# Moving the first late modulation projection into the last head pair's level loop, with its own PSUM rows

A Trainium2 kernel in raw Bass, reviewed for correctness before it was run.

## The reference

~~~python
import jax, jax.numpy as jnp
from jax import lax
import numpy as np
D_MODEL = 1024
BATCH = 1
SEQ = 512
DEPTH = 2
DEC_BATCH = 8
DEC_SEQ = 1
PAST_LEN = 2048
PAGE_SIZE = 128
N_A = DEPTH // 2
N_B = DEPTH - N_A
RWKV_HEAD = 64
RWKV_H = D_MODEL // RWKV_HEAD
DECAY_LORA = 64
AAA_LORA = 64
N_MIX = 6
GN_EPS = 64e-5
MLA_H = 8
QK_NOPE = 128
QK_ROPE = 64
V_HEAD = 128
Q_LORA = 384
KV_LORA = 256
ROPE_THETA = 10000.0
ATTN_SCALE = (QK_NOPE + QK_ROPE) ** -0.5
Q_BLOCK = 128
EPS = 1e-6
kernel_name = "yoco_rwkv7_mla_step"
def rmsnorm(x, g):
    xf = x.astype(jnp.float32)
    y = xf * lax.rsqrt(jnp.mean(xf * xf, axis=-1, keepdims=True) + EPS)
    return (y * g.astype(jnp.float32)).astype(x.dtype)
def rope(x, pos):
    half = x.shape[-1] // 2
    inv = ROPE_THETA ** (-jnp.arange(half, dtype=jnp.float32) / half)
    ang = pos.astype(jnp.float32)[:, None] * inv[None, :]
    cos, sin = jnp.cos(ang)[:, None, :], jnp.sin(ang)[:, None, :]
    x1 = x[..., :half].astype(jnp.float32)
    x2 = x[..., half:].astype(jnp.float32)
    return jnp.concatenate([x1 * cos - x2 * sin, x1 * sin + x2 * cos], axis=-1).astype(x.dtype)
def rwkv7_time_mix(h, h_prev, S0, mu, w_in, w0, w1, w2, a0, a1, a2, k_k, k_a, r_k, gn_w, gn_b, w_out):
    B, T, D = h.shape
    f32 = jnp.float32
    xx = jnp.concatenate([h_prev[:, None, :].astype(h.dtype), h[:, :-1]], axis=1) - h
    xm = h[:, :, None, :] + xx[:, :, None, :] * mu
    proj = jnp.einsum('btmd,mde->btme', xm[:, :, :4], w_in)
    r, k, v, g = proj[:, :, 0], proj[:, :, 1], proj[:, :, 2], proj[:, :, 3]
    xw, xa = xm[:, :, 4], xm[:, :, 5]
    w_log = -jax.nn.softplus(-(w0 + jnp.tanh(xw @ w1) @ w2).astype(f32)) - 0.5
    decay = jnp.exp(-jnp.exp(w_log))
    a = jax.nn.sigmoid((a0 + (xa @ a1) @ a2).astype(f32))
    heads = lambda t: t.astype(f32).reshape(B, T, RWKV_H, RWKV_HEAD)
    kk = heads(k * k_k)
    kk = kk / jnp.maximum(jnp.sqrt(jnp.sum(kk * kk, axis=-1, keepdims=True)), 1e-12)
    k_mod = k.astype(f32) * (1.0 + (a - 1.0) * k_a.astype(f32))
    r_h, k_h, v_h, w_h, a_h = heads(r), heads(k_mod), heads(v), heads(decay), heads(a)
    seqs = tuple(jnp.moveaxis(t, 1, 0) for t in (r_h, w_h, k_h, v_h, kk, a_h))
    def step(S, inp):
        r_t, w_t, k_t, v_t, kk_t, a_t = inp
        sa = jnp.einsum('bhij,bhj->bhi', S, -kk_t)
        S = (S * w_t[:, :, None, :] + sa[..., None] * (kk_t * a_t)[:, :, None, :]
             + v_t[..., None] * k_t[:, :, None, :])
        return S, jnp.einsum('bhij,bhj->bhi', S, r_t)
    S_fin, ys = lax.scan(step, S0.astype(f32), seqs)
    y = jnp.moveaxis(ys, 0, 1)
    mean = jnp.mean(y, axis=-1, keepdims=True)
    var = jnp.mean(jnp.square(y - mean), axis=-1, keepdims=True)
    y = ((y - mean) * lax.rsqrt(var + GN_EPS)).reshape(B, T, D) * gn_w.astype(f32) + gn_b.astype(f32)
    bonus = jnp.sum(r_h * k_h * r_k.astype(f32), axis=-1, keepdims=True) * v_h
    y = (y + bonus.reshape(B, T, D)) * jax.nn.silu(g.astype(f32))
    return y.astype(h.dtype) @ w_out, S_fin.astype(S0.dtype), h[:, -1]
def shared_kv(x, c, pos, kv_ada_w, kv_ada_b, kv_norm, kv_w_a, kv_a_norm):
    shift, scale = jnp.split(c @ kv_ada_w + kv_ada_b, 2, axis=-1)
    h = rmsnorm(x, kv_norm) * (1.0 + scale[:, None, :]) + shift[:, None, :]
    kv = h @ kv_w_a
    c_kv = rmsnorm(kv[..., :KV_LORA], kv_a_norm)
    k_pe = rope(kv[..., None, KV_LORA:], pos)[:, :, 0]
    return c_kv, k_pe
def _attend_block(q_lat, q_pe, c_kv, k_pe, q_pos, k_pos):
    s = (jnp.einsum('bqhc,bkc->bhqk', q_lat, c_kv).astype(jnp.float32)
         + jnp.einsum('bqhr,bkr->bhqk', q_pe, k_pe).astype(jnp.float32)) * ATTN_SCALE
    s = jnp.where(k_pos[None, None, None, :] <= q_pos[None, None, :, None], s, -jnp.inf)
    p = jax.nn.softmax(s, axis=-1)
    return jnp.einsum('bhqk,bkc->bqhc', p.astype(c_kv.dtype), c_kv)
def mla_attend(q_lat, q_pe, c_kv, k_pe, q_pos, k_pos):
    B, T = q_lat.shape[0], q_lat.shape[1]
    if T <= Q_BLOCK or T % Q_BLOCK:
        return _attend_block(q_lat, q_pe, c_kv, k_pe, q_pos, k_pos)
    nb = T // Q_BLOCK
    split = lambda t: jnp.moveaxis(t.reshape(B, nb, Q_BLOCK, *t.shape[2:]), 1, 0)
    def blk(args):
        ql, qp, qpos = args
        return _attend_block(ql, qp, c_kv, k_pe, qpos, k_pos)
    out = lax.map(blk, (split(q_lat), split(q_pe), q_pos.reshape(nb, Q_BLOCK)))
    return jnp.moveaxis(out, 0, 1).reshape(B, T, MLA_H, KV_LORA)
def mla_mix(h, pos, c_kv, k_pe, k_pos, kv_w_b, w_in, q_norm, w_q, w_out):
    B, T, _ = h.shape
    qg = h @ w_in
    q_a, gate = qg[..., :Q_LORA], qg[..., Q_LORA:]
    q = jnp.einsum('btr,rhe->bthe', rmsnorm(q_a, q_norm), w_q)
    q_nope, q_pe = q[..., :QK_NOPE], rope(q[..., QK_NOPE:], pos)
    w_uk, w_uv = kv_w_b[..., :QK_NOPE], kv_w_b[..., QK_NOPE:]
    q_lat = jnp.einsum('bthn,chn->bthc', q_nope, w_uk)
    o_lat = mla_attend(q_lat, q_pe, c_kv, k_pe, pos, k_pos)
    o = jnp.einsum('bthc,chv->bthv', o_lat, w_uv).reshape(B, T, MLA_H * V_HEAD)
    return (o * jax.nn.silu(gate)) @ w_out
def trunk(x, c, pos, shift0, S0, past_ckv, past_kpe, layer_p, a_p, kv_p, kv_w_b, b_p):
    ada_w, ada_b, norm_pre, norm_post = layer_p
    new_S, new_shift = [], []
    c_kv = k_pe = keys = None
    for i in range(DEPTH):
        shift, scale, gate = jnp.split(c @ ada_w[i] + ada_b[i], 3, axis=-1)
        h = rmsnorm(x, norm_pre[i]) * (1.0 + scale[:, None, :]) + shift[:, None, :]
        if i < N_A:
            y, S_i, sh_i = rwkv7_time_mix(h, shift0[i], S0[i], *(p[i] for p in a_p))
            new_S.append(S_i)
            new_shift.append(sh_i)
        else:
            if keys is None:
                c_kv, k_pe = shared_kv(x, c, pos, *kv_p)
                if past_ckv is None:
                    keys = (c_kv, k_pe, pos)
                else:
                    k_pos = jnp.arange(past_ckv.shape[1] + x.shape[1], dtype=jnp.int32)
                    keys = (jnp.concatenate([past_ckv, c_kv], axis=1),
                            jnp.concatenate([past_kpe, k_pe], axis=1), k_pos)
            y = mla_mix(h, pos, keys[0], keys[1], keys[2], kv_w_b, *(p[i - N_A] for p in b_p))
        x = x + gate[:, None, :] * rmsnorm(y, norm_post[i])
    return x, jnp.stack(new_S), jnp.stack(new_shift), c_kv, k_pe
def setup_inputs(seed: int = 0) -> dict:
    key = jax.random.key(seed)
    ks = iter(jax.random.split(key, 64))
    def nrm(shape, scale=1.0):
        return jax.random.normal(next(ks), shape, jnp.float32) * scale
    D = D_MODEL
    n_pages = PAST_LEN // PAGE_SIZE
    n_used = DEC_BATCH * n_pages
    n_phys = n_used + n_used // 4
    page_table = jax.random.permutation(next(ks), n_phys)[:n_used].reshape(DEC_BATCH, n_pages).astype(jnp.int32)
    H, K = RWKV_H, RWKV_HEAD
    return {
        "x_prompt": nrm((BATCH, SEQ, D)),
        "x_sample": nrm((DEC_BATCH, DEC_SEQ, D)),
        "c_prompt": nrm((BATCH, D)),
        "c_sample": nrm((DEC_BATCH, D)),
        "state_wkv": nrm((N_A, DEC_BATCH, H, K, K), 0.3),
        "state_shift": nrm((N_A, DEC_BATCH, D)),
        "cache_kv_latent": nrm((n_phys, PAGE_SIZE, KV_LORA)),
        "cache_k_rope": nrm((n_phys, PAGE_SIZE, QK_ROPE)),
        "page_table": page_table,
        "ada_w": nrm((DEPTH, D, 3 * D), 0.5 * D ** -0.5),
        "ada_b": nrm((DEPTH, 3 * D), 0.02),
        "norm_pre": 1.0 + nrm((DEPTH, D), 0.02),
        "norm_post": 1.0 + nrm((DEPTH, D), 0.02),
        "a_mu": jax.random.uniform(next(ks), (N_A, N_MIX, D), jnp.float32),
        "a_w_in": nrm((N_A, 4, D, D), D ** -0.5),
        "a_w0": -2.0 + nrm((N_A, D), 0.5),
        "a_w1": nrm((N_A, D, DECAY_LORA), D ** -0.5),
        "a_w2": nrm((N_A, DECAY_LORA, D), 0.5 * DECAY_LORA ** -0.5),
        "a_a0": nrm((N_A, D), 0.3),
        "a_a1": nrm((N_A, D, AAA_LORA), D ** -0.5),
        "a_a2": nrm((N_A, AAA_LORA, D), 0.5 * AAA_LORA ** -0.5),
        "a_k_k": 0.85 + nrm((N_A, D), 0.02),
        "a_k_a": 1.0 + nrm((N_A, D), 0.02),
        "a_r_k": nrm((N_A, H, K), 0.1),
        "a_gn_w": 1.0 + nrm((N_A, D), 0.02),
        "a_gn_b": nrm((N_A, D), 0.02),
        "a_w_out": nrm((N_A, D, D), D ** -0.5),
        "kv_ada_w": nrm((D, 2 * D), 0.5 * D ** -0.5),
        "kv_ada_b": nrm((2 * D,), 0.02),
        "kv_norm": 1.0 + nrm((D,), 0.02),
        "kv_w_a": nrm((D, KV_LORA + QK_ROPE), D ** -0.5),
        "kv_a_norm": 1.0 + nrm((KV_LORA,), 0.02),
        "kv_w_b": nrm((KV_LORA, MLA_H, QK_NOPE + V_HEAD), KV_LORA ** -0.5),
        "b_w_in": nrm((N_B, D, Q_LORA + MLA_H * V_HEAD), D ** -0.5),
        "b_q_norm": 1.0 + nrm((N_B, Q_LORA), 0.02),
        "b_w_q": nrm((N_B, Q_LORA, MLA_H, QK_NOPE + QK_ROPE), Q_LORA ** -0.5),
        "b_w_out": nrm((N_B, MLA_H * V_HEAD, D), (MLA_H * V_HEAD) ** -0.5),
    }
def reference(x_prompt, x_sample, c_prompt, c_sample, state_wkv, state_shift, cache_kv_latent,
              cache_k_rope, page_table, ada_w, ada_b, norm_pre, norm_post, a_mu, a_w_in, a_w0,
              a_w1, a_w2, a_a0, a_a1, a_a2, a_k_k, a_k_a, a_r_k, a_gn_w, a_gn_b, a_w_out,
              kv_ada_w, kv_ada_b, kv_norm, kv_w_a, kv_a_norm, kv_w_b, b_w_in, b_q_norm, b_w_q,
              b_w_out):
    layer_p = (ada_w, ada_b, norm_pre, norm_post)
    a_p = (a_mu, a_w_in, a_w0, a_w1, a_w2, a_a0, a_a1, a_a2, a_k_k, a_k_a, a_r_k, a_gn_w, a_gn_b, a_w_out)
    kv_p = (kv_ada_w, kv_ada_b, kv_norm, kv_w_a, kv_a_norm)
    b_p = (b_w_in, b_q_norm, b_w_q, b_w_out)
    B, T, D = x_prompt.shape
    pos_p = jnp.arange(T, dtype=jnp.int32)
    shift0_p = jnp.zeros((N_A, B, D), x_prompt.dtype)
    S0_p = jnp.zeros((N_A, B, RWKV_H, RWKV_HEAD, RWKV_HEAD), x_prompt.dtype)
    y_prompt, wkv_p, shift_p, ckv_p, kpe_p = trunk(
        x_prompt, c_prompt, pos_p, shift0_p, S0_p, None, None, layer_p, a_p, kv_p, kv_w_b, b_p)
    DB, n_pages = page_table.shape
    past_len = n_pages * cache_kv_latent.shape[1]
    past_ckv = cache_kv_latent[page_table].reshape(DB, past_len, KV_LORA)
    past_kpe = cache_k_rope[page_table].reshape(DB, past_len, QK_ROPE)
    pos_s = past_len + jnp.arange(x_sample.shape[1], dtype=jnp.int32)
    y_sample, wkv_s, shift_s, ckv_s, kpe_s = trunk(
        x_sample, c_sample, pos_s, state_shift, state_wkv, past_ckv, past_kpe,
        layer_p, a_p, kv_p, kv_w_b, b_p)
    return (y_prompt, y_sample, wkv_p, shift_p, ckv_p, kpe_p, wkv_s, shift_s, ckv_s, kpe_s)
_drawn_inputs = setup_inputs
def setup_inputs(seed=0):
    import zlib
    import numpy as np
    out = dict(_drawn_inputs(seed))
    spreads = {}
    factors = {'norm_post': 4.63, 'a_gn_w': 6.062, 'a_gn_b': 6.429, 'kv_norm': 3.155, 'b_q_norm': 6.515}
    for name, (base, spread) in spreads.items():
        noise = np.random.default_rng([zlib.crc32(name.encode()), seed]).standard_normal(out[name].shape)
        drawn = base * np.exp(spread * noise) if base else spread * noise
        out[name] = __import__('jax').numpy.asarray(drawn.astype(out[name].dtype))
    for name, factor in factors.items():
        out[name] = (out[name] * factor).astype(out[name].dtype)
    return out
~~~

## The kernel before

This version passed the check below.

Parts that the change does not touch are left out, as marked.

~~~python
from contextlib import ExitStack
import numpy as np
import concourse.bass as bass
from concourse import mybir
F32 = mybir.dt.float32
I32 = mybir.dt.int32
ALU = mybir.AluOpType
ACT = mybir.ActivationFunctionType
AX_X = mybir.AxisListType.X
P = 128
D = 1024
KT = D // P
T = 512
NS = 8
N = T + NS
HALF = N // 2
HD = 64
PAIRS = D // P
C = 64
NCH = T // C
TT = T // P
BLK = 2 * TT
LEVELS = (2, 4, 8, 16, 32)
NLEV = len(LEVELS)
LORA = 64
GN_EPS = 64e-5
EPS = 1e-6
H = 8
NOPE = 128
ROPE = 64
QL = 384
QT = QL // P
KVL = 256
ROPE_THETA = 10000.0
SCALE = float(NOPE + ROPE) ** -0.5
PAGE = 128
NPAGES = 16
PAST = NPAGES * PAGE
NEG = -1e30
(V_PRE0, V_PRE1, V_POST0, V_POST1, V_MU, V_W0, V_A0, V_KK, V_KA, V_RK, V_GNW, V_GNB, V_KVN) = (
    0, 1, 2, 3, 4, 10, 11, 12, 13, 14, 15, 16, 17)
NVEC = 18
ADA_COLS = 512
ADA_GROUPS = 8 * D // ADA_COLS
ADA_MT = ADA_COLS // P
MOD_TILES = 8 * KT
M_SH0, M_SC0, M_G0, M_SH1, M_SC1, M_G1, M_SHK, M_SCK = (KT * i for i in range(8))
E05 = float(np.exp(np.float32(-0.5)))
ADA_FIRST = 4
ADA_PAIRS = PAIRS
U_R, U_K, U_W, U_A, U_V, U_SS, U_G, U_TV, U_BO, U_TB = range(10)
NUSE = 10
ARENA = 9580
def build(nc, d, o):
    ctx = ExitStack()
    with ctx:
        def sb(name, shape, dt=F32):
            return ctx.enter_context(nc.sbuf_tensor(name, shape, dt))
        def sem(name):
            return ctx.enter_context(nc.semaphore(name))
        ring = sb("ring", [P, 3, 4096])
        R0 = sb("R0", [P, KT, N])
        R1 = sb("R1", [P, KT, N])
        R2 = sb("R2", [P, KT, N])
        XM = sb("XM", [P, 4, KT, N])
        vecs = sb("vecs", [P, NVEC, KT])
        ident = sb("ident", [P, P])
        ones = sb("ones", [P, P])
        cT = sb("cT", [P, KT, 1 + NS])
        adab = sb("adab", [P, MOD_TILES])
        mod = sb("mod", [P, MOD_TILES, 1 + NS])
# ... lines 72 to 74 left out
        def cutter(flat, size):
            used = [0]
            def cut(n):
                a = flat[:, used[0]:used[0] + n]
                used[0] += n
                assert used[0] <= size, (used[0], size)
                return a
            return cut
        cutA = cutter(arena, ARENA)
        cutX = cutter(ring[:, 2, :], 4096)
        cut0 = cutter(R0[:, :, :].rearrange("p a b -> p (a b)"), KT * N)
        cut2 = cutter(R2[:, :, :].rearrange("p a b -> p (a b)"), KT * N)
# ... lines 87 to 99 left out
        SS = [cutA(P) for _ in range(2)]
        Sout = rhs
        AR = [cutA(2 * T).rearrange("p (c a t) -> p c a t", c=NCH, a=2) for _ in range(2)]
        Vx = [cutA(TT * 192).rearrange("p (c x) -> p c x", c=TT) for _ in range(2)]
        BK = [cutA(2 * T).rearrange("p (a c j) -> p a c j", a=2, c=TT) for _ in range(2)]
        pc = cutA(2 * NCH).rearrange("p (s c) -> p s c", s=2)
        MM = cutX(BLK * 256).rearrange("p (b q t) -> p b q t", b=BLK, q=4)
# ... lines 107 to 117 left out
        Bt, Kt_ = cutA(T), cutA(T)
        arow = [ring[0:9, 2, 2048 + 512 * i:2560 + 512 * i] for i in range(2)]
        yc = Zt.rearrange("p b t -> p (b t)")
        ysq = Tm.rearrange("p b t -> p (b t)")
        lora1 = ring[:, 2, 0:KT * P].rearrange("p (k e) -> p k e", k=KT)
        shin = ring[:, 2, KT * P:KT * P + KT * NS].rearrange("p (k n) -> p k n", k=KT)
        shout = ring[:, 2, 1200:1200 + KT * (1 + NS)].rearrange("p (k n) -> p k n", k=KT)
        pj = ctx.enter_context(nc.psum_tensor("pj", [P, 2, 2, 512], F32))
        bk = ctx.enter_context(nc.psum_tensor("bk", [P, 4, 512], F32))
        pjs = [pj[:, s, :, 0:HALF] for s in range(2)]
        def two(ap):
            return ap.rearrange("p (a n) -> p a n", a=2)
        Sd = XM[:, 0, :, :].rearrange("p k n -> p (k n)")[:, 0:HD * HD].rearrange("p (i j) -> p i j", i=HD)
        Wd1 = XM[:, 1, :, :].rearrange("p k n -> p (k n)")[:, 0:HD * HD].rearrange("p (i j) -> p i j", i=HD)
        Wd2 = XM[:, 2, :, :].rearrange("p k n -> p (k n)")[:, 0:HD * HD].rearrange("p (i j) -> p i j", i=HD)
        Y = XM[:, 3, :, :]
        GATE = XM[:, 3, :, :]
        HN = XM[:, 1, :, :]
        HK = XM[:, 2, :, :]
        H1 = XM[:, 0, :, :]
        SQ = R2[:, :, :]
        QN = XM[:, 2, :, :]
        R2g = R2[:, :, :].rearrange("p a b -> p (a b)")
        QP = R2g[:, 0:4 * N].rearrange("p (i n) -> p i n", i=4)
        UV = R2g[:, 4 * N:4 * N + 2048].rearrange("p (a e) -> p a e", a=2)
        KN = XM[:, 1, :, :].rearrange("p k n -> p (k n)")[:, 0:H * T].rearrange("p (h t) -> p h t", h=H)
        VN = XM[:, 0, :, :].rearrange("p k n -> p (k n)")[:, 0:TT * D].rearrange("p (t e) -> p t e", t=TT)
        OG = QN
# ... lines 146 to 169 left out
        PN = rtmp[:, 0:T]
# ... lines 171 to 180 left out
        orow = shared[0:NS, 1680:1680 + 512]
        laterow = shared[0:9, 2192:2192 + 512]
        R1g = R1[:, :, :].rearrange("p a b -> p (a b)")
        CKg = [R1g[:, 0:4096], ring[:, 1, :], ring[:, 0, :]]
        CRg = [ring[:, 2, i * 1024:(i + 1) * 1024] for i in range(3)]
        CK = [x.rearrange("p (t c) -> p t c", t=NPAGES) for x in CKg]
        CR = [x.rearrange("p (t c) -> p t c", t=NPAGES) for x in CRg]
        qag = qa.rearrange("p a n -> p (a n)")
        KC = [x.rearrange("p (a k) -> p a k", a=2) for x in (ring[:, 2, 3072:4096], qag[:, 0:1024])]
        KR = [decbuf[:, :, :, :].rearrange("p a b c -> p (a b c)")[0:ROPE], qag[0:ROPE, 1024:1536]]
        WO = [ring[:, 0, :], R1g[:, 0:4096]]
# ... lines 192 to 243 left out
        s_xr = sem("x_loaded_again")
        s_w = [sem(f"weights_loaded{i}") for i in range(3)]
        s_wu = sem("weights_used")
        s_adb = sem("later_ada_tiles_stored")
        s_dt = sem("decode_factors_turned")
# ... lines 249 to 261 left out
        s_odt = sem("output_rows_turned")
        s_lr = sem("late_ada_rows_stored")
        s_lt = sem("late_ada_rows_turned")
        s_oa = sem("output_tile_stored")
# ... lines 266 to 290 left out
        s_bw = [sem("b_w_out_loaded0"), sem("b_w_out_loaded1")]
        s_sm = sem("attention_scores_done")
        s_sd1 = sem("attention_row_max")
        s_sa1 = sem("attention_exp_done")
        s_sd2 = sem("attention_rows_scaled")
        s_pt1 = sem("attention_rows_turned")
        s_pa1 = sem("attention_rows_turned_stored")
        s_po = sem("attention_output_done")
        s_pog = sem("attention_output_gated")
        s_kt = sem("cache_tiles_turned")
        s_kta = sem("cache_tiles_turned_by_act")
        s_ktd = sem("cache_tiles_turned_by_dve")
        s_ds = sem("decode_scores_done")
        s_dse = sem("decode_scores_stored")
        s_dsd = sem("decode_row_max")
        s_dsa = sem("decode_exp_done")
        s_dpt = sem("decode_weights_turned")
        s_dpa = sem("decode_weights_stored")
        s_dv = sem("decode_values_done")
        s_dvs = sem("decode_values_scaled")
        s_dot = sem("decode_values_turned")
        s_dvd = sem("decode_latent_ready")
        s_qpd = sem("decode_q_rope_moved")
        s_ckr = sem("decode_new_row_moved")
        s_do = sem("decode_output_done")
        s_y = sem("result_stored")
        LATE = ADA_FIRST + ADA_PAIRS
        stream = [("ada", LATE), ("w_out", 0), ("w_out", 1), ("ada", LATE + 1), ("ada", LATE + 2), ("ada", LATE + 3),
                  ("b_w_in", 0), ("b_w_in", 1), ("b_w_in", 2), ("kv_w_a", 0), ("w_q", 0), ("w_q", 1), ("uk", 0)]
        SI = {key: n for n, key in enumerate(stream)}
        NADA = ADA_GROUPS - LATE
        SPL = 4
        NQ_O, NQ_R, NQ_A = 0, KT + 1, 2 * KT + 1
        NQ_O1 = NQ_A + QT
        B_Q, B_PE, B_K, B_V, B_L = 11, 19, 27, 35, 43
        def rope_slot(u):
            return pjs[u % 2] if (u - 8) // 2 % 2 == 0 else bk[:, 2 * (u % 2):2 * (u % 2) + 2, 0:HALF]
        NSTEP = TT * H
        def scored(n):
            return 5 * (n // TT) + n % TT + 1
        def used(n):
            name, g = stream[n]
            if name == "ada":
                return s_wu, g - LATE + 1
            return {"w_out": (s_om, KT) if g else (s_ow, 1), "kv_w_a": (s_kvm, 5), "b_w_in": (s_bm, QT + 4 * g),
                    "w_q": (s_bm, B_K if g else B_PE), "uk": (s_bm, B_L + 1)}[name]
        block = ctx.enter_context(nc.Block())
        def counter(eng, own):
            count = {}
            def mark(ins, s=None):
                s = own if s is None else s
                count[id(s)] = count.get(id(s), 0) + 1
                ins.then_inc(s, 1)
                return s, count[id(s)]
            def then(ins, s=None):
                eng.wait_ge(*mark(ins, s))
            return then, mark
        def store_state(sp, m):
            sp.wait_ge(s_Soa, m + 1)
            for h in range(2):
                sp.dma_start(o["wkv_p"][2 * m + h], Sout[h * HD:(h + 1) * HD, h * HD:(h + 1) * HD]).then_inc(s_Sst, 16)
        @block.sync
        def _(sp):
            for name, dst in (("cT", cT[:, :, :]), ("ident", ident[:, :]), ("ones", ones[:, :]),
                              ("vecs", vecs[:, :, :]), ("adab", adab[:, :])):
                sp.dma_start(dst, d[name]).then_inc(s_const, 16)
            for g in range(ADA_FIRST):
                if g == 1:
                    sp.dma_start(R0[:, :, :], d["xT"]).then_inc(s_x, 16)
                if g >= 2:
                    sp.wait_ge(s_ada_mm, g - 1)
                sp.dma_start(ring[:, g % 2, :], d["ada"][g]).then_inc(s_ada[g % 2], 16)
            def pair_weights(m):
                sp.dma_start(ring[:, m % 2, :], d["w_in"][m]).then_inc(s_pw[m % 2], 16)
                sp.dma_start(lora2[:, m % 2, :], d["lora2"][m]).then_inc(s_pw[m % 2], 16)
            def ada_group(j):
                sp.dma_start(ring[:, j % 2, :], d["ada"][ADA_FIRST + j]).then_inc(s_adl[j % 2], 16)
            def load(n):
                name, g = stream[n]
                src = d[name][g]
                sp.dma_start(ring[:, n % 3, 0:src.shape[1]], src).then_inc(s_w[n % 3], 16)
            for m in range(2):
                sp.wait_ge(s_ada_mm, ADA_FIRST - 1 + m)
# ... lines 374 to 419 left out
        def _(act):
            then, mark = counter(act, s_act)
            A = nc.scalar.activation
# ... lines 423 to 518 left out
                mark(A(yc, bk[:, 2, :], ACT.Identity), s_gna)
                act.wait_ge(s_ada_mm, ADA_FIRST + m + 1)
                mark(A(adarow, pj[0:9, 0, 1, :], ACT.Identity), s_adr)
                act.wait_ge(s_So, m + 1)
                mark(A(Sout, bk[:, 3, 0:P], ACT.Identity), s_Soa)
                act.wait_ge(s_gnd, m + 1)
                mark(A(ysq, yc, ACT.Square), s_gna)
                act.wait_ge(s_gnp, 2 * m + 2)
                then(A(ysq, bk[:, 1, :], ACT.Ln, scale=1.0 / HD, bias=GN_EPS))
                mark(A(ysq, ysq, ACT.Exp, scale=-0.5), s_gna)
            for part in ("r", "k", "wa", "v", "kk", "cum", "g", "tv", "tb"):
                prep(0, part)
            for m in range(PAIRS):
                more = m + 1 < PAIRS
                if more:
                    for part in ("r", "k", "wa", "v"):
                        prep(m + 1, part)
                for ch in range(NCH):
                    scan(m, ch)
                    if more and ch == 1:
                        prep(m + 1, "kk")
                    if more and ch == 2:
                        prep(m + 1, "cum")
                    if more and ch == 3:
                        prep(m + 1, "g")
                    if more and ch == 6:
                        prep(m + 1, "tv")
                norm(m)
                if more:
                    prep(m + 1, "tb")
            act.wait_ge(s_yT, PAIRS)
            act.wait_ge(s_pp, 3 * PAIRS)
            act.wait_ge(s_Sst, 32 * PAIRS)
            def ada_rows(i):
                act.wait_ge(s_wu, i + 1)
                mark(A(laterow, bk[0:9, 0, :], ACT.Identity), s_lr)
            def ada_tiles(i):
                act.wait_ge(s_lt, i + 1)
                for t in range(ADA_MT):
                    n = ADA_MT * (LATE + i) + t
                    mark(A(mod[:, n, :], bk[:, 1, 9 * t:9 * t + 9], ACT.Identity, bias=adab[:, n:n + 1]), s_adb)
            act.wait_ge(s_dt, 1)
            mark(A(dturn[0:HD, 0:4, :], pj[0:HD, 0, 0, :].rearrange("p (q j) -> p q j", q=4), ACT.Identity))
            then(A(dturn[0:HD, 4:6, :], pj[0:HD, 0, 1, 0:256].rearrange("p (q j) -> p q j", q=2), ACT.Identity), s_dta)
            for hp in range(2):
                act.dma_start(dq[hp * HD:(hp + 1) * HD], dturn[0:HD, :, hp * HD:(hp + 1) * HD]).then_inc(s_dq, 16)
            def out_tile(layer, t):
                act.wait_ge(s_om, KT * layer + t + 1)
                if t < SPL:
                    ps, sq, y = pj[:, t % 2, 0, :], SQ[:, t, 0:T], Y[:, t, 0:T]
                else:
                    ps, sq, y = pjs[t % 2], two(SQ[:, t, :]), two(Y[:, t, :])
                mark(A(sq, ps, ACT.Square), s_nq)
                mark(A(y, ps, ACT.Identity), s_oa)
            def out_rows(layer):
                act.wait_ge(s_ow, layer + 1)
                mark(A(orow, bk[0:NS, 3, :], ACT.Identity), s_owa)
            def out_rows_turned(layer):
                act.wait_ge(s_odt, layer + 1)
                ps = bk[:, 3, 0:SPL * NS].rearrange("p (t s) -> p t s", t=SPL)
                mark(A(Y[:, 0:SPL, T:N], ps, ACT.Identity))
                mark(A(SQ[:, 0:SPL, T:N], ps, ACT.Square), s_nq)
            nn = [0]
            def rstd(x):
                nn[0] += 1
                act.wait_ge(s_nd, nn[0])
                then(A(x, x, ACT.Ln))
                mark(A(x, x, ACT.Exp, scale=-0.5), s_na)
            ada_rows(0)
            out_tile(0, 0)
            ada_tiles(0)
# ... lines 590 to 618 left out
            for t in range(QT + KT):
                act.wait_ge(s_bm, t + 1)
                if t < QT:
                    mark(A(two(SQ[:, t, :]), pjs[t % 2], ACT.Square), s_nq)
                    mark(A(two(qa[:, t, :]), pjs[t % 2], ACT.Identity), s_ba)
                else:
                    g = GATE[:, t - QT, :]
                    then(A(two(g), pjs[t % 2], ACT.Exp, scale=-1.0))
# ... lines 627 to 631 left out
            for t in range(5):
                n = P if t < TT else NS
                act.wait_ge(s_kvm, t + 1)
                then(A(rtmp[0:n, 0:KVL], bk[0:n, t % 2, 0:KVL], ACT.Square, accum_out=kss[0:n, 0:1]), s_kva)
# ... lines 636 to 705 left out
        def _(pe):
# ... lines 707 to 715 left out
            for g in range(ADA_FIRST):
                pe.wait_ge(s_ada[g % 2], 16 * (g // 2 + 1))
                if g >= 2:
                    pe.wait_ge(s_adr, g - 1)
                w = ring[:, g % 2, :].rearrange("p (k e) -> p k e", k=KT)
                for k in range(KT):
                    last = mm(bk[0:9, g % 2, :], cT[:, k, :], w[:, k, :], start=(k == 0), stop=(k == KT - 1))
                last.then_inc(s_ada_mm, 1)
                if g >= 1:
# ... lines 725 to 734 left out
            for e in range(2):
# ... lines 736 to 740 left out
                last.then_inc(s_hid, 1)
            def project(m, e, k0=0, k1=KT):
                s = e % 2
                if k0 == 0:
                    if m == 0:
                        if e == 3:
                            pe.wait_ge(s_xmp, 1)
                        else:
                            pe.wait_ge(s_xm, (4, 5, 3)[e])
                    if e == 0:
# ... lines 751 to 753 left out
                        if m >= 1:
                            pe.wait_ge(s_ra, 7 * m - 1)
                        else:
                            pe.wait_ge(s_hida, 2)
                    if e == 1 and m >= 1:
# ... lines 759 to 761 left out
                    if e == 3:
                        pe.wait_ge(s_ra, 7 * m + 4)
                w = ring[:, m % 2, :].rearrange("p (e k c) -> p e k c", e=4, k=KT)
                for k in range(k0, k1):
                    for a in range(2):
                        last = mm(pj[:, s, a, 0:HALF], w[:, e, k, :], XM[:, e, k, a * HALF:(a + 1) * HALF],
                                  start=(k == 0), stop=(k == KT - 1))
                if k1 == KT:
                    last.then_inc(s_pjm, 1)
            def lora(m, e):
# ... lines 772 to 780 left out
            def head_sums(m, which):
                if which == 0:
                    pe.wait_ge(s_ra, 7 * m + 5)
                else:
                    pe.wait_ge(s_pd, 5 * m + 3)
                    pe.wait_ge(s_rd, 3 * m + 2)
                x = sqk if which == 0 else tmb
                for a in range(2):
                    last = mm(pj[:, which, a, 0:HALF], bones, x[:, a * HALF:(a + 1) * HALF], start=True, stop=True)
# ... lines 790 to 802 left out
            def chunk_products(m, half):
                v = m % 2
                if half == 1:
                    pe.wait_ge(s_pd, 5 * m + 4)
                    if m >= 1:
                        pe.wait_ge(s_gna, 3 * m - 2)
                        pe.wait_ge(s_Soa, m)
                elif m >= 1:
                    pe.wait_ge(s_gna, 3 * m)
                for h in range(2):
# ... lines 813 to 831 left out
            def blocks(out, lhsT, rhs_):
                for b in range(BLK):
                    for cp in range(2):
                        r = slice(cp * C, (cp + 1) * C)
                        last = mm(bk[r, out, b * C:(b + 1) * C], lhsT[r, b, :], rhs_[r, b, :], start=True, stop=True)
                return last
            def level_z(m, l):
                pe.wait_ge(s_Te, (NLEV + 1) * m + l + 1)
# ... lines 840 to 845 left out
            def ada_slice(m, k):
                if k == 0:
                    pe.wait_ge(s_adl[m % 2], 16 * (m // 2 + 1))
                    pe.wait_ge(s_rd, 3 * m + 4 if m + 1 < PAIRS else 3 * m + 3)
                    pe.wait_ge(s_ada_out, ADA_FIRST + m)
                w = ring[:, m % 2, :].rearrange("p (k e) -> p k e", k=KT)
                last = mm(pj[0:9, 0, 1, :], cT[:, k, :], w[:, k, :], start=(k == 0), stop=(k == KT - 1))
                if k == KT - 1:
                    last.then_inc(s_ada_mm, 1)
            def fill(m, ch, gap):
                if ch < 3 and m + 1 < PAIRS:
                    k = 2 + 2 * ch + gap
                    project(m + 1, 3, k, k + 1)
                k = 2 * (ch - 3) + gap if ch < 6 else ch
                if ch >= 3 and (ch < 6 or gap == 0):
                    ada_slice(m, k)
# ... lines 862 to 872 left out
                pe.wait_ge(s_Se, n + m + 1)
                if ch == 0:
                    pe.wait_ge(s_Te, (NLEV + 1) * (m + 1))
                mm(bk[pr, 3, 0:P], AR[v][:, ch, 0, :], SS[ch % 2], start=True, stop=False)
                for h in range(2):
                    last = mm(bk[pr, 3, h * HD:(h + 1) * HD], MM[pr, h * TT + t, 2, :],
                              Vx[v][pr, t, h * P:h * P + HD], start=False, stop=(h == 1))
                last.then_inc(s_sc, 1)
                fill(m, ch, 0)
                pe.wait_ge(s_sce, 2 * n + 1)
                for h in range(2):
                    last = mm(bk[pr, 0, h * HD:(h + 1) * HD], Tt[pr, h * TT + t, :], rhs[pr, h * HD:(h + 1) * HD],
                              start=True, stop=True)
                last.then_inc(s_sc, 1)
                fill(m, ch, 1)
                pe.wait_ge(s_sce, 2 * n + 2)
                mm(bk[:, 1, 0:P], BK[v][pr, 0, t, :], both(SAx[pr]), start=True, stop=False)
                mm(bk[:, 1, 0:P], BK[v][pr, 1, t, :], both(Vx[v][pr, t, :]), start=False, stop=True).then_inc(s_sc, 1)
                y = bk[:, 2, ch * C:(ch + 1) * C]
                mm(y, SS[ch % 2], AR[v][:, ch, 1, :], start=True, stop=False)
                for h in range(2):
                    mm(y, SAx[pr, h * HD:h * HD + P], MM[pr, h * TT + t, 1, :], start=False, stop=False)
                    last = mm(y, Vx[v][pr, t, h * HD:h * HD + P], MM[pr, h * TT + t, 3, :],
                              start=False, stop=(h == 1))
                last.then_inc(s_sc, 1)
            def norm(m):
                pe.wait_ge(s_gna, 3 * m + 1)
                mm(bk[:, 0, :], bones, yc, start=True, stop=True).then_inc(s_gnp, 1)
                ada_turn(m)
                pe.wait_ge(s_Se, (NCH + 1) * (m + 1))
                tr(bk[:, 3, 0:P], SS[0], ident[:, :]).then_inc(s_So, 1)
                if m + 1 < PAIRS:
                    chunk_products(m + 1, 1)
                pe.wait_ge(s_gna, 3 * m + 2)
                mm(bk[:, 1, :], bones, ysq, start=True, stop=True).then_inc(s_gnp, 1)
            pe.wait_ge(s_mask, 112)
            project(0, 0)
            project(0, 1)
            lora(0, 0)
            lora(0, 1)
            project(0, 2)
            head_sums(0, 0)
            project(0, 3)
            turn_v(0)
            head_sums(0, 1)
            chunk_products(0, 1)
            turn_bk(0)
            for m in range(PAIRS):
                more = m + 1 < PAIRS
                chunk_products(m, 0)
                if more:
                    project(m + 1, 0, 0, KT // 2)
                plain_products(m)
                if more:
                    project(m + 1, 0, KT // 2, KT)
                for l in range(NLEV):
                    level_z(m, l)
                    if more:
                        if l == 0:
                            project(m + 1, 1, 0, KT // 2)
                        if l == 1:
                            project(m + 1, 1, KT // 2, KT)
                            lora(m + 1, 0)
                        if l == 2:
                            lora(m + 1, 1)
                            project(m + 1, 2, 0, KT // 2)
                        if l == 3:
                            project(m + 1, 2, KT // 2, KT)
                        if l == 4:
                            project(m + 1, 3, 0, 2)
                    level_t(m, l)
                for ch in range(NCH):
                    scan(m, ch)
                    if more and ch == 0:
                        head_sums(m + 1, 0)
                    if more and ch == 4:
                        turn_v(m + 1)
                    if more and ch == 5:
                        head_sums(m + 1, 1)
                norm(m)
                if more:
                    turn_bk(m + 1)
            def arrived(n):
                pe.wait_ge(s_w[n % 3], 16 * (n // 3 + 1))
            pe.wait_ge(s_yT, PAIRS)
            pe.wait_ge(s_Soa, PAIRS)
            pe.wait_ge(s_pp, 3 * PAIRS)
            for q in range(6):
                last = tr(pj[0:HD, 0, q // 4, (q % 4) * P:(q % 4 + 1) * P], decbuf[:, q, :, :].rearrange("p m s -> p (m s)"),
                          ident[:, :])
            last.then_inc(s_dt, 1)
            def ada(i):
                n = SI[("ada", LATE + i)]
                arrived(n)
                pe.wait_ge(s_lr, i)
                w = ring[:, n % 3, :].rearrange("p (k e) -> p k e", k=KT)
                for k in range(KT):
                    last = mm(bk[0:9, 0, :], cT[:, k, :], w[:, k, :], start=(k == 0), stop=(k == KT - 1))
                last.then_inc(s_wu, 1)
            def ada_turn(i):
                pe.wait_ge(s_lr, i + 1)
                pe.wait_ge(s_adb, ADA_MT * i)
                for t in range(ADA_MT):
                    last = tr(bk[:, 1, 9 * t:9 * t + 9], laterow[:, t * P:(t + 1) * P], ident[0:9, 0:9])
                last.then_inc(s_lt, 1)
            def prompt_sum(src, k, last):
                return mm(bk[:, 2, :], ones[:, :], src[:, k, 0:T], start=(k == 0), stop=last)
            def decode_sum(src, k, last):
                return mm(bk[:, 3, 0:NS], ones[:, :], src[:, k, T:N], start=(k == 0), stop=last)
            def out_weights(layer, g):
                if layer == 0:
                    n = SI[("w_out", g)]
                    arrived(n)
                    w = ring[:, n % 3, :]
                else:
                    w = WO[g]
                    pe.wait_ge(s_bw[g], 16)
                return w.rearrange("p (k e) -> p k e", k=KT)
            def out_tile(layer, t, src):
                w = out_weights(layer, t // 4)[:, :, (t % 4) * P:(t % 4 + 1) * P]
                if t >= 2:
                    pe.wait_ge(s_oa, KT * layer + t - 1)
                if t < SPL:
                    for k in range(KT):
                        last = mm(pj[:, t % 2, 0, :], w[:, k, :], src[:, k, 0:T], start=(k == 0), stop=(k == KT - 1))
                else:
                    for k in range(KT):
                        for a in range(2):
                            last = mm(pj[:, t % 2, a, 0:HALF], w[:, k, :], src[:, k, a * HALF:(a + 1) * HALF],
                                      start=(k == 0), stop=(k == KT - 1))
                last.then_inc(s_om, 1)
            def out_rows(layer, src):
                w = out_weights(layer, 0)
                for k in range(KT):
                    last = mm(bk[0:NS, 3, :], src[:, k, T:N], w[:, k, :], start=(k == 0), stop=(k == KT - 1))
                last.then_inc(s_ow, 1)
            def turn_out_rows(layer):
                pe.wait_ge(s_owa, layer + 1)
                for t in range(SPL):
                    last = tr(bk[:, 3, t * NS:(t + 1) * NS], orow[:, t * P:(t + 1) * P], ident[0:NS, 0:NS])
                last.then_inc(s_odt, 1)
            def finish_sums(layer):
                pe.wait_ge(s_nq, (NQ_O, NQ_O1)[layer] + KT + 1)
                for t in range(KT):
                    decode_sum(SQ, t, t == KT - 1)
                pe.wait_ge(s_acc, (KT - 1) * (layer + 1))
                last = mm(bk[:, 2, :], ones[:, :], SQ[:, 0, 0:T], start=True, stop=True)
                last.then_inc(s_ns, 1)
            ada(0)
            pe.wait_ge(s_dta, 1)
            out_tile(0, 0, R1)
            ada_turn(0)
            for t in range(1, SPL):
                out_tile(0, t, R1)
            pe.wait_ge(s_ydm, 32)
            tr(pj[:, 1, 1, 0:HD], ydt[0:HD, :], ident[0:HD, 0:HD]).then_inc(s_ydt, 1)
            ada(1)
            pe.wait_ge(s_r1, 1)
            out_rows(0, R1)
            out_tile(0, SPL, R1)
            turn_out_rows(0)
            ada_turn(1)
            for t in range(SPL + 1, KT):
                out_tile(0, t, R1)
            finish_sums(0)
            pe.wait_ge(s_nd, 1)
            for k in range(KT):
                pe.wait_ge(s_nq, NQ_R + k + 1)
                prompt_sum(SQ, k, k == KT - 1)
                last = decode_sum(SQ, k, k == KT - 1)
            last.then_inc(s_ns, 1)
            for i in range(2, NADA):
                ada(i)
                ada_turn(i)
            pe.wait_ge(s_hh, 2)
            pe.wait_ge(s_hha, KT // 2)
            for t in range(QT + KT):
                g = 0 if t < QT else 1 + (t - QT) // 4
                n = SI[("b_w_in", g)]
                arrived(n)
                wid = 384 if g == 0 else 512
                e = t if g == 0 else (t - QT) % 4
                w = ring[:, n % 3, 0:KT * wid].rearrange("p (k e) -> p k e", k=KT)
                if 2 <= t < QT + 2:
                    pe.wait_ge(s_ba, t - 1)
# ... lines 1058 to 1064 left out
                if t == QT:
# ... lines 1066 to 1069 left out
                    last.then_inc(s_ns, 1)
            n = SI[("kv_w_a", 0)]
            arrived(n)
            kw = ring[:, n % 3, 0:KT * 384].rearrange("p (k e) -> p k e", k=KT)
            pe.wait_ge(s_hh, 3)
            def kv_turn(t):
                c = P if t < TT else NS
                pe.wait_ge(s_kvn, t + 1)
                pe.wait_ge(s_kvs, t)
# ... lines 1079 to 1082 left out
            for t in range(5):
                c = P if t < TT else NS
                if t >= 2:
                    pe.wait_ge(s_kvn, t - 1)
# ... lines 1087 to 1094 left out
            for u in range(16):
                n = SI[("w_q", u // 8)]
                arrived(n)
                w = ring[:, n % 3, 0:QT * D].rearrange("p (k e) -> p k e", k=QT)
                out = pjs[(B_Q + u) % 2] if u < 8 else rope_slot(u)
                if u < 2:
                    pe.wait_ge(s_bd, KT - 1 + u)
                elif u < 8:
                    pe.wait_ge(s_ba, B_Q + u - 1)
                elif u < 12:
                    pe.wait_ge(s_ba, B_PE)
                    pe.wait_ge(s_kvn, 5)
                    pe.wait_ge(s_kvs, 5)
                else:
                    pe.wait_ge(s_bd, KT + (u - 8) // 2 - 1)
                e = u if u < 8 else (u - 8) // 2 + 4 * (u % 2)
                for k in range(QT):
                    for a in range(2):
                        last = mm(out[:, a, :], w[:, k, e * P:(e + 1) * P], qa[:, k, a * HALF:(a + 1) * HALF],
                                  start=(k == 0), stop=(k == QT - 1))
                last.then_inc(s_bm, 1)
            n = SI[("uk", 0)]
            arrived(n)
            uk = ring[:, n % 3, 0:2048].rearrange("p (a e) -> p a e", a=2)
            ukT = ring[:, n % 3, 2048:4096].rearrange("p (h c) -> p h c", h=H)
            pe.wait_ge(s_bd, KT + 3)
            for h in range(H):
# ... lines 1122 to 1257 left out
        def _(pool):
            then, mark = counter(pool, s_pool)
            G = nc.gpsimd
# ... lines 1261 to 1305 left out
            def rows_of(s_):
                return bass.IndirectOffsetOnAxis(ap=pidx[:, s_:s_ + 1], axis=0)
            def gather_latents(s_):
                G.indirect_dma_start(CKg[s_ % 3], None, d["cache_c"], rows_of(s_)).then_inc(s_ck[s_ % 3], 16)
# ... lines 1310 to 1326 left out
        def _(dve):
            then, mark = counter(dve, s_dve)
            V = nc.vector
            dve.wait_ge(s_const, 80)
            def ada(g):
                dve.wait_ge(s_adt, g + 1)
                mark(V.tensor_tensor(mod[:, ADA_MT * g:ADA_MT * (g + 1), :],
                                     bk[:, 2 + g % 2, 0:36].rearrange("p (t n) -> p t n", n=9),
                                     adab[:, ADA_MT * g:ADA_MT * (g + 1)].unsqueeze(2).to_broadcast([P, ADA_MT, 9]),
                                     ALU.add), s_ada_out)
            ada(0)
            dve.wait_ge(s_ss, 1)
            then(V.tensor_scalar(two(stat), pjs[0], 1.0 / D, EPS, ALU.mult, ALU.add), s_ms)
# ... lines 1340 to 1342 left out
            for g in range(1, ADA_FIRST):
                ada(g)
            dve.wait_ge(s_ada_out, ADA_FIRST)
            then(V.tensor_scalar(A0[:, :, :], mod[:, M_SC0:M_SC0 + KT, :], 1.0, None, ALU.add))
# ... lines 1347 to 1370 left out
            def chunk(x):
                return x[:, 0:T].rearrange("p (c t) -> p c t", c=NCH)
            def prep(m, part):
                v = m % 2
# ... lines 1375 to 1421 left out
            def level_one(m):
# ... lines 1423 to 1427 left out
                for x, dst, a in ((MM[:, :, 0, :], Tt, 1), (Mab, Tm, 0)):
                    then(V.scalar_tensor_tensor(dst, x, -1.0, lv1[:, a, :].unsqueeze(1).to_broadcast([P, BLK, C]),
                                                ALU.mult, ALU.mult))
                    then(V.tensor_tensor(dst, dst, idb, ALU.add), s_Te if a else None)
            def level_z(m, l):
                dve.wait_ge(s_Z, NLEV * m + l + 1)
# ... lines 1434 to 1529 left out
            def mean(width):
# ... lines 1531 to 1533 left out
                then(V.tensor_scalar(st[:, T:N], bk[:, 3, 0:NS], 1.0 / width, EPS, ALU.mult, ALU.add), s_nd)
                return nn[0]
            all_k = lambda x: x.unsqueeze(1).to_broadcast([P, KT, N])
            b9 = lambda x: x.unsqueeze(2).to_broadcast([P, KT, 9])
# ... lines 1538 to 1582 left out
            for t in range(5):
                c = P if t < TT else NS
                ps = bk[0:c, t % 2, :]
                dve.wait_ge(s_kva, t + 1)
# ... lines 1587 to 1666 left out
def host_layout(i):
    f = np.float32
    def feat(a):
        a = np.asarray(a)
        lead = a.shape[:-1]
        a = a.reshape(*lead, KT, P)
        return np.moveaxis(a, -1, 0)
    def cols(a, width):
        k, n = a.shape
        return np.ascontiguousarray(a.reshape(k // P, P, n // width, width).transpose(2, 1, 0, 3))
    r = {}
    x = np.concatenate([i["x_prompt"][0], i["x_sample"][:, 0]], 0)
    r["xT"] = np.ascontiguousarray(x.T.reshape(KT, P, N).transpose(1, 0, 2))
    c = np.concatenate([i["c_prompt"], i["c_sample"]], 0)
    r["cT"] = np.ascontiguousarray(c.T.reshape(KT, P, 1 + NS).transpose(1, 0, 2))
    r["shiftT"] = np.ascontiguousarray(i["state_shift"][0].T.reshape(KT, P, NS).transpose(1, 0, 2))
    ada = np.concatenate([i["ada_w"][0], i["ada_w"][1], i["kv_ada_w"]], 1)
    r["ada"] = cols(ada, ADA_COLS).reshape(ADA_GROUPS, P, 4096)
    r["adab"] = np.ascontiguousarray(np.concatenate([i["ada_b"][0], i["ada_b"][1], i["kv_ada_b"]]).reshape(MOD_TILES, P).T)
    vs = [i["norm_pre"][0], i["norm_pre"][1], i["norm_post"][0], i["norm_post"][1], *i["a_mu"][0],
# ... lines 1687 to 1741 left out
    r["scanm"] = np.broadcast_to(np.where(np.arange(N) < T, np.arange(N) % C != 0, False).astype(f), (P, N)).copy()
    return r
OUTS = {"shift": (P, KT, 1 + NS), "wkv_p": (2 * PAIRS, HD, HD), "wkv_s": (P, HD, HD), "ckv": (N, KVL),
        "kpe": (N, ROPE), "y": (P, KT, N)}
def kernel(**inputs):
# ... lines 1747 to 1750 left out
    d = {k: nc.dram_tensor(f"in_{k}", a.shape, mybir.dt.from_np(a.dtype), kind="ExternalInput").ap()
         for k, a in arrays.items()}
    o = {k: nc.dram_tensor(f"out_{k}", s, F32, kind="ExternalOutput").ap() for k, s in OUTS.items()}
# ... lines 1754 to 1758 left out
    ckv, kpe = np.asarray(r["out_ckv"]), np.asarray(r["out_kpe"])
    return (y[None, 0:T], y[T:, None], np.asarray(r["out_wkv_p"])[None, None], sh[0][None, None],
            ckv[None, 0:T], kpe[None, 0:T], wkv_s, sh[1:][None], ckv[T:, None], kpe[T:, None])
~~~

## The change

The first late modulation group (`("ada", LATE)`) used to run as one block of eight matmuls after the scan. The change spreads those matmuls over levels 1 to 4 of the last pair, where no next pair's projections fill the tensor engine's gaps. Its nine output rows move to `pj[0:9, 1, 0, :]`, so the accumulation can stay open while the levels and the scan use the `bk` banks. The scalar engine picks the rows up through the same `late_rows` helper, and later groups keep `bk[0:9, 0, :]`.

~~~diff
--- before.py
+++ after.py
@@ -322,8 +322,10 @@
         SPL = 4
         NQ_O, NQ_R, NQ_A = 0, KT + 1, 2 * KT + 1
         NQ_O1 = NQ_A + QT
         B_Q, B_PE, B_K, B_V, B_L = 11, 19, 27, 35, 43
+        def late_rows(i):
+            return pj[0:9, 1, 0, :] if i == 0 else bk[0:9, 0, :]
         def rope_slot(u):
             return pjs[u % 2] if (u - 8) // 2 % 2 == 0 else bk[:, 2 * (u % 2):2 * (u % 2) + 2, 0:HALF]
         NSTEP = TT * H
         def scored(n):
@@ -550,9 +552,9 @@
             act.wait_ge(s_pp, 3 * PAIRS)
             act.wait_ge(s_Sst, 32 * PAIRS)
             def ada_rows(i):
                 act.wait_ge(s_wu, i + 1)
-                mark(A(laterow, bk[0:9, 0, :], ACT.Identity), s_lr)
+                mark(A(laterow, late_rows(i), ACT.Identity), s_lr)
             def ada_tiles(i):
                 act.wait_ge(s_lt, i + 1)
                 for t in range(ADA_MT):
                     n = ADA_MT * (LATE + i) + t
@@ -904,8 +906,19 @@
                 if m + 1 < PAIRS:
                     chunk_products(m + 1, 1)
                 pe.wait_ge(s_gna, 3 * m + 2)
                 mm(bk[:, 1, :], bones, ysq, start=True, stop=True).then_inc(s_gnp, 1)
+            def arrived(n):
+                pe.wait_ge(s_w[n % 3], 16 * (n // 3 + 1))
+            def late_ada(i, k0, k1):
+                n = SI[("ada", LATE + i)]
+                if k0 == 0:
+                    arrived(n)
+                w = ring[:, n % 3, :].rearrange("p (k e) -> p k e", k=KT)
+                for k in range(k0, k1):
+                    last = mm(late_rows(i), cT[:, k, :], w[:, k, :], start=(k == 0), stop=(k == KT - 1))
+                if k1 == KT:
+                    last.then_inc(s_wu, 1)
             pe.wait_ge(s_mask, 112)
             project(0, 0)
             project(0, 1)
             lora(0, 0)
@@ -939,8 +952,10 @@
                         if l == 3:
                             project(m + 1, 2, KT // 2, KT)
                         if l == 4:
                             project(m + 1, 3, 0, 2)
+                    elif l >= 1:
+                        late_ada(0, 2 * (l - 1), 2 * l)
                     level_t(m, l)
                 for ch in range(NCH):
                     scan(m, ch)
                     if more and ch == 0:
@@ -951,25 +966,18 @@
                         head_sums(m + 1, 1)
                 norm(m)
                 if more:
                     turn_bk(m + 1)
-            def arrived(n):
-                pe.wait_ge(s_w[n % 3], 16 * (n // 3 + 1))
             pe.wait_ge(s_yT, PAIRS)
             pe.wait_ge(s_Soa, PAIRS)
             pe.wait_ge(s_pp, 3 * PAIRS)
             for q in range(6):
                 last = tr(pj[0:HD, 0, q // 4, (q % 4) * P:(q % 4 + 1) * P], decbuf[:, q, :, :].rearrange("p m s -> p (m s)"),
                           ident[:, :])
             last.then_inc(s_dt, 1)
             def ada(i):
-                n = SI[("ada", LATE + i)]
-                arrived(n)
                 pe.wait_ge(s_lr, i)
-                w = ring[:, n % 3, :].rearrange("p (k e) -> p k e", k=KT)
-                for k in range(KT):
-                    last = mm(bk[0:9, 0, :], cT[:, k, :], w[:, k, :], start=(k == 0), stop=(k == KT - 1))
-                last.then_inc(s_wu, 1)
+                late_ada(i, 0, KT)
             def ada_turn(i):
                 pe.wait_ge(s_lr, i + 1)
                 pe.wait_ge(s_adb, ADA_MT * i)
                 for t in range(ADA_MT):
@@ -1017,9 +1025,8 @@
                     decode_sum(SQ, t, t == KT - 1)
                 pe.wait_ge(s_acc, (KT - 1) * (layer + 1))
                 last = mm(bk[:, 2, :], ones[:, :], SQ[:, 0, 0:T], start=True, stop=True)
                 last.then_inc(s_ns, 1)
-            ada(0)
             pe.wait_ge(s_dta, 1)
             out_tile(0, 0, R1)
             ada_turn(0)
             for t in range(1, SPL):
~~~

## The check

The check is the build for the chip, then a run in the instruction-level simulator with its race detector on. The run must end, and the outputs must be finite and agree with the reference within bounds. The ways it can end:

A. it passes
B. a data race: two accesses to the same memory (SBUF, PSUM or DRAM) that nothing orders, a PSUM bank conflict among them
C. a semaphore race: a wait that different increments can meet, or an increment or clear that is not ordered with a wait and can change what the wait sees
D. deadlock or hang: instructions wait on each other for ever, whether the build finds the cycle, the simulator stops, or the run times out
E. NaN or inf turns up in an output or on the way
F. wrong values: finite, but they differ from the reference by more than the check allows
G. a read of memory that was never written or still holds another tile's data, or an access out of bounds
H. the build refuses the kernel: no space, an operand or instruction that the hardware rules do not allow, or a check of the builder such as low-precision accumulation
I. the chip stops the program with an error

## The review, before the run

**Loop coverage.** `PAIRS` is 8, so `more` is false only at m = 7. The `elif l >= 1` then calls `late_ada(0, 2 * (l - 1), 2 * l)` for l = 1 to 4, which gives k ranges 0–2, 2–4, 4–6 and 6–8. Start falls on k = 0, stop on k = 7, and there is one `s_wu` increment. `arrived` and `late_ada` are defined before use. Safe.

**After the matmuls.** `ada_rows(0)` waits `s_wu >= 1` and reads the same `late_rows(0)`. The next write to bank (1,0) is `out_tile(0, 1)`. It follows `ada_turn(0)`, which waits `s_lr >= 1`. The decode turns and `out_tile(0, 0)` use slot 0. Safe.

**Open accumulation.** In pair 7 `fill` issues only `ada_slice`, into `pj[0:9, 0, 1, :]`. Levels and scan use `bk`. `ada_slice` waits on `s_ada_out`, which suggests that `ada_turn(m)` also lives in bank (0,1). No second start should reach bank (1,0).

**Semaphores.** `s_wu` still rises in order, because `ada(1)` waits `s_lr >= 1`. `load(3)` may now see `s_wu >= 1` sooner, but by then all eight matmuls have finished with `ring[:, 0, :]`. Safe.

**Weights.** Stream entry 0 goes to ring slot 0. Ada group 6 last used that slot, in pair 6. The load lines are withheld. If `load(0)` sits behind `store_state(7)`, which waits `s_Soa >= 8`, then `arrived(0)` in pair 7 is a cycle and the kernel hangs. A prefetch when slot 0 frees after pair 6 is more natural.

**The old contents of `pj[:, 1, 0, :]`.** This is the doubtful place.
- The visible waits let the use of each slot be worked out. `head_sums(m, 0)` waits `s_ra` 7m+5, the read of v. `project(m, 0)` waits `s_ra` 7m−1, the sixth scalar-engine read of the previous pair.
- That leaves a seventh scalar-engine read. It fits `prep(m, "tb")`, the last scalar-engine part of a pair.
- `BK` takes 2 × 4 transposes of 128 columns, 1024 fp32 columns or two full banks. Slot 0 is claimed again after only the sixth read, so the turned B and K factors most likely fill slot 1, bank (1,0) included.
- For pairs before the last, `project(m + 1, 1)` is the next writer of slot 1. It has its own guard, `if e == 1 and m >= 1:`, whose lines are withheld.

At m = 7 that projection does not run, and `late_ada` inherits no such guard. Its only wait is `arrived(n)`, a DMA semaphore.

The other waits between `turn_bk(7)` and l = 1 do not appear to cover it:
- `chunk_products(7, 0)` waits `s_gna >= 21`, and the scalar engine marks that in `norm(6)`, before it runs `prep(7, "tb")`.
- `level_z` waits `s_Te`, which the vector engine raises.
- The scalar engine's visible main loop has no level step, so the level handshakes give no edge back to its read.
- The wait for `BK` should come in the scan, after the last `late_ada` call.

So the scalar engine's read of the turned factors (`s_ra` = 56) and the k = 0 matmul into partitions 0–8 of the same bank look unordered. The write probably comes later in time, but a race detector asks for a semaphore path. The Trainium skill's page "PSUM — Partial Sum Buffer" says to guard PSUM per bank and quadrant, since the hardware does not arbitrate.

**Numerics and shapes.** Operands, the accumulation order over k and the 512-column width are unchanged. Nine rows of one bank are legal.

Least trusted: the first `late_ada` matmul at m = 7, l = 1, into slot 1 with no wait on its last reader. A withheld vector-engine wait on `s_ra` could still close it.

A 27%, B 53%, C 2%, D 11%, E 1%, F 3%, G 1%, H 1%, I 1%

Forecast: B

## The result

The version failed with a data race.

~~~text
PsumBankConflict: PSUM bank conflict (core 0): PE WRITE(pj) and the earlier Activation READ(pj) both use PSUM bank 2, partitions 0-31, and nothing orders them: the earlier instruction is Activation instruction #325 and engine PE is only synchronized with Activation instructions through #324. Two engines may not access one 2048-byte PSUM bank within the same 32-partition quadrant at the same time, reads included and whether or not their bytes overlap (here partitions 0-127 on Activation and 0-8 on PE): the bank is one single-ported RAM per partition and the hardware does not arbitrate. On trn2 the NEFF runs to completion and NRT reports TRAINIUM_NC_ERROR_TYPE_PSUM_COLLISION (NRT_EXEC_COMPLETED_WITH_ERR, code 1004), a colliding read can return corrupted data and a colliding Activation or DVE write is mostly dropped; measured for every pairing of a PE write, an Activation read or write and a DVE read or write in one block, clean across quadrants and across banks. Order the two with a semaphore wait, or put them on different banks. (neuron-cc's scheduler fences such pairs, in a pass concourse does not run; Tile serializes the accesses to each PSUM bank.)
Prior Instruction I-851 : ACT Activation wait:S[projection_slot_filled]>=80 out=[dt.float32@arena_set+7464:[[9580, 128], [1, 1024]]] in=[dt.float32@pj_set+1024:[[2048, 128], [1, 1024]], 0, 1, 0] func=ActivationFunctionType.Identity  update:S[projection_slot_read_by_act]++1
Current Instruction I-5580 :  PE Matmult wait:S[weights_loaded0]>=16 out=[dt.float32@pj_set+1024:[[2048, 9], [1, 512]]] in=[dt.float32@ring_set:[[12288, 128], [1, 512]], dt.float32@cT_set:[[72, 128], [1, 9]]] start_tensor_calc=True stop_tensor_calc=False tile_size=(128, 32) tile_position=(0, 0) 
~~~

## The repair

A later version passed the same check. Against the failing version:

~~~diff
--- before.py
+++ after.py
@@ -907,18 +907,20 @@
                     chunk_products(m + 1, 1)
                 pe.wait_ge(s_gna, 3 * m + 2)
                 mm(bk[:, 1, :], bones, ysq, start=True, stop=True).then_inc(s_gnp, 1)
             def arrived(n):
                 pe.wait_ge(s_w[n % 3], 16 * (n // 3 + 1))
             def late_ada(i, k0, k1):
                 n = SI[("ada", LATE + i)]
                 if k0 == 0:
                     arrived(n)
+                    if i == 0:
+                        pe.wait_ge(s_ra, 7 * PAIRS)
                 w = ring[:, n % 3, :].rearrange("p (k e) -> p k e", k=KT)
                 for k in range(k0, k1):
                     last = mm(late_rows(i), cT[:, k, :], w[:, k, :], start=(k == 0), stop=(k == KT - 1))
                 if k1 == KT:
                     last.then_inc(s_wu, 1)
             pe.wait_ge(s_mask, 112)
             project(0, 0)
             project(0, 1)
             lora(0, 0)
@@ -994,18 +996,20 @@
                     w = ring[:, n % 3, :]
                 else:
                     w = WO[g]
                     pe.wait_ge(s_bw[g], 16)
                 return w.rearrange("p (k e) -> p k e", k=KT)
             def out_tile(layer, t, src):
                 w = out_weights(layer, t // 4)[:, :, (t % 4) * P:(t % 4 + 1) * P]
                 if t >= 2:
                     pe.wait_ge(s_oa, KT * layer + t - 1)
+                elif layer == 0 and t == 1:
+                    pe.wait_ge(s_lr, 1)
                 if t < SPL:
                     for k in range(KT):
                         last = mm(pj[:, t % 2, 0, :], w[:, k, :], src[:, k, 0:T], start=(k == 0), stop=(k == KT - 1))
                 else:
                     for k in range(KT):
                         for a in range(2):
                             last = mm(pj[:, t % 2, a, 0:HALF], w[:, k, :], src[:, k, a * HALF:(a + 1) * HALF],
                                       start=(k == 0), stop=(k == KT - 1))
                 last.then_inc(s_om, 1)
~~~

## Which parts matter

Each of these was run through the same check:

- only the part of the repair at lines 916 to 916 (from `w = ring[:, n % 3, :].rearrange("p (k e) -> p k e", k=KT)`) of the failing version: passed the check
- only the part of the repair at lines 1003 to 1003 (from `if t < SPL:`) of the failing version: failed with a data race, as before

## Why

**The two accesses.** The tool's current instruction is the matmul with `start_tensor_calc=True stop_tensor_calc=False` that writes `pj_set+1024`, 9 partitions by 512 columns. `pj` is `[P, 2, 2, 512]`, so offset 1024 is slot 1, bank 0. That is `late_rows(0)`, `pj[0:9, 1, 0, :]`. Its only listed wait is `weights_loaded0 >= 16`, which is `arrived(0)`. It is therefore the k = 0 matmul of `late_ada(0, 0, 2)`, issued at m = 7, l = 1.

The prior instruction is an Activation copy. It reads 1024 columns from the same offset on 128 partitions, both banks of slot 1, and writes 1024 columns of the arena. It waits for `projection_slot_filled >= 80`. With `NUSE = 10` uses per pair and `PAIRS = 8`, 80 is the last use of the last pair, and the last use in the list is `U_TB`. The size agrees with `BK`, which is `2 * T` = 1024 columns. So this is the read of the turned B and K factors in `prep(7, "tb")`.

**Why nothing orders them.** The scalar engine runs `norm(6)` and then `prep(7, "tb")`. The tensor engine runs `turn_bk(7)` and then pair 7.
- `chunk_products(7, 0)` waits `s_gna >= 21`. Three marks per `norm` over seven pairs make 21, and the last one comes before the "tb" read.
- The report says the same: the read is Activation instruction #325, and the tensor engine is synchronized only through #324.
- None of the waits on the path to level 1 carries an edge back to the later read, or the checker would have accepted the write.

Before the change, group 0 used `bk[0:9, 0, :]` after the whole scan. In earlier pairs the next slot-1 writer is `project(m + 1, 1)`, under its own guard `if e == 1 and m >= 1:`. Pair 7 has no such projection. `late_ada` took over the slot without taking over a wait for its last reader.

**The repair.** The cure is `pe.wait_ge(s_ra, 7 * PAIRS)` before the k = 0 matmul. The existing waits show seven `s_ra` counts per pair, so 56 means that the last scalar-engine read counted on `s_ra` for the last pair has completed. Program order on the tensor engine covers the later k ranges. It cannot close a cycle through `turn_bk(7)`, which fills the slot and stands earlier in the same stream. The run with only this part passed. It is a real ordering, not a way to silence the check.

The other part, `pe.wait_ge(s_lr, 1)` in `out_tile`, has nothing to do with the fault: alone it failed with the same race. It is also redundant in this order, because `ada_turn(0)` already waits `s_lr >= 1` before `out_tile(0, 1)`.

**Not settled.** The declarations of `s_ra` and the bodies of `prep` and `turn_bk` are left out. Their identity rests on the semaphore name in the report, the counts, and the fact that the repair works. No run shows whether the two accesses ever overlap in time.

## On a chip

Possibly: if the matmul reached the bank during the read, the Trainium skill's page "PSUM — Partial Sum Buffer" says the chip does not arbitrate, the run ends with status 1004, and the colliding read mostly returns wrong data, here part of the B and K factors of the last pair. An earlier matmul would overwrite nine rows in one of the two banks that hold those factors before they were read. Several dependent steps lie between the turn and level 1, and nothing shown tells whether the timing ever brings the two together.

## The review in hindsight

The forecast was right, and so was the place. The deciding step was: "At m = 7 that projection does not run, and `late_ada` inherits no such guard. Its only wait is `arrived(n)`, a DMA semaphore." The review reached it by asking who last read slot 1. It counted seven `s_ra` marks per pair from the visible waits and matched the 1024 columns of `BK` to two banks of `pj`.

The count `s_gna >= 21`, placed before `prep(7, "tb")`, then ruled out the most likely ordering edge. The report names the same pair of instructions, and the repair waits for the very value, 56, that the review derived.

Its finding that `out_tile(0, 1)` was already ordered by `ada_turn(0)` also held, since the version with only the first wait passed. The suspicion of a hang over the weight load was left open for want of the load lines. The same passing run closes it.

## What to carry to other kernels

When work moves earlier into a PSUM bank that another phase uses, find the last reader of that bank at the new place and check for a semaphore path from that read to the new first write. Look hardest at the last trip of a loop: the guard that protected the slot may belong to a next-trip step that does not run there. A wait on the operand's DMA does not by itself order accesses to the output bank, and a wait on an engine's earlier mark does not cover the instruction right after it.
